# A change to a kernel

A Trainium2 kernel in raw Bass. Each change is traced through the code before it is run; then its result is given, and at the end why.

## The inputs

From the reference program:

~~~python
D_MODEL = 1024
BATCH = 1
SEQ = 256
DEPTH = 2
EPS = 1e-6
GLA_HEADS = 4
GLA_DK = 128
GLA_DV = 256
GLA_GATE_RANK = 16
GLA_GATE_TAU = 16.0
GLA_CHUNK = 64
GLA_PROJ = GLA_HEADS * (2 * GLA_DK + 2 * GLA_DV) + GLA_GATE_RANK
SWA_HEADS = 16
SWA_KV_HEADS = 4
SWA_GROUP = SWA_HEADS // SWA_KV_HEADS
SWA_HEAD_DIM = 64
SWA_WINDOW = 128
SWA_BLOCK = 128
ROT_DIM = SWA_HEAD_DIM // 4
ROPE_THETA = 500000.0
PEER_HEADS = 8
PEER_N_KEYS = 128
PEER_EXPERTS = PEER_N_KEYS * PEER_N_KEYS
PEER_TOPK = 16
PEER_QDIM = 256
PEER_BLOCK = 128
DEPTH_2 = 1
RET_HEADS = 4
RET_DK = 256
RET_DV = 256
RET_CHUNK = 128
MLA_HEADS = 8
MLA_NOPE = 128
MLA_ROPE = 64
MLA_V = 128
MLA_Q_LORA = 384
MLA_KV_LORA = 256
ATTN_BLOCK = 128
ROPE_THETA_2 = 10000.0
N_GROUPS = 4
EXPERTS_PER_GROUP = 8
TOP_K = 2
D_EXPERT = 256
RET_QK_W = RET_HEADS * RET_DK
RET_V_W = RET_HEADS * RET_DV
MLA_V_W = MLA_HEADS * MLA_V
IN_W = sum(SPLITS)
_drawn_inputs = setup_inputs
def setup_inputs(seed=0):
    out = dict(first_inputs(seed))
    for name, value in second_inputs(seed + 1).items():
        if name != "x":
            out[name + "_2"] = value
    return out
def setup_inputs(seed=0):
    import zlib
    import numpy as np
    out = dict(_drawn_inputs(seed))
    spreads = {}
    factors = {'norm_g': 3.077,
     'gla_b_g2': 3.75,
     'gla_norm_g': 5.56,
     'kv_mod_b': 4.792,
     'kv_norm_g': 8.0,
     'swa_sinks': 6.986,
     'norm1_2': 7.397,
     'norm2_2': 4.484,
     'q_norm_2': 8.0,
     'kv_norm_2': 8.0,
     'b_grp_2': 8.0,
     'b_exp_2': 6.089,
     'final_norm_2': 2.844}
    for name, (base, spread) in spreads.items():
        noise = np.random.default_rng([zlib.crc32(name.encode()), seed]).standard_normal(out[name].shape)
        drawn = base * np.exp(spread * noise) if base else spread * noise
        out[name] = __import__('jax').numpy.asarray(drawn.astype(out[name].dtype))
    for name, factor in factors.items():
        out[name] = (out[name] * factor).astype(out[name].dtype)
    return out
~~~

## The kernel

This version passes the check below. Parts that the changes do not touch are left out, as marked.

~~~python
from contextlib import ExitStack
import numpy as np
import concourse.bass as bass
from concourse import mybir
F32 = mybir.dt.float32
F32R = mybir.dt.float32r
I32 = mybir.dt.int32
U32 = mybir.dt.uint32
ALU = mybir.AluOpType
ACT = mybir.ActivationFunctionType
AX = mybir.AxisListType
P = 128
# ... lines 13 to 15 left out
TT = T // P
# ... lines 17 to 21 left out
PH, NK, TOPK = 8, 128, 16
# ... lines 23 to 32 left out
GROUP = 4
GROUPS = T // GROUP
TABLE_TILE = NK - GROUPS
# ... lines 36 to 39 left out
N_V = NK
V_ROWS = 3 * NK // 2
# ... lines 42 to 50 left out
UP_FROM = tuple(NK - 2 * UP_ROWS * len(segs) for segs in MODS_UP)
# ... lines 52 to 62 left out
STREAM = [
    ("mod", 40),
    ("gla_gl", 1), ("gla_q", 4), ("gla_k", 4), ("gla_v", 8), ("gla_og", 8), ("gla_out", 8),
    ("peer0_q", 16), ("peer0_u", NK), ("peer0_v", 3 * NK // 2),
    ("kv_k", 4), ("kv_v", 4), ("swa_q", 8), ("swa_out", 8),
    ("peer1_q", 16), ("peer1_u", NK), ("peer1_v", 3 * NK // 2),
# ... lines 69 to 77 left out
CONSTS = [("ident", 128), ("ones", 128), ("iota", 128), ("cols", 8)]
# ... lines 79 to 84 left out
    at, out = 0, {}
# ... lines 86 to 107 left out
def shape_constants():
# ... lines 109 to 113 left out
    c["iota"] = np.tile(r, (P, 1))
# ... lines 115 to 161 left out
def block_program(nc, stream, vecs, xin, pos, wg2, subk, consts, consts_g, consts_s, consts2, consts_e, out):
    ctx = ExitStack()
    with ctx:
# ... lines 165 to 180 left out
        route = mean[:, 0:3, :]
# ... lines 182 to 185 left out
        hot1 = hT[:, 4:8, :].rearrange("p s (k n) -> p (s k) n", k=2)
        hot2 = a_parts[:, :, :, :].rearrange("p x a t -> p (x a t)").rearrange("p (s n) -> p s n", n=P)
# ... lines 188 to 190 left out
        ARENA = NK * T
# ... lines 192 to 197 left out
        bank = [ctx.enter_context(nc.psum_tensor(f"bank{i}", [P, 512], F32)) for i in range(8)]
# ... lines 199 to 203 left out
        ident, ones, iota = C("ident"), C("ones"), C("iota")
        one_col = C("cols")[:, 4:5]
# ... lines 206 to 217 left out
        def sem(name):
            if name not in sems:
                sems[name] = ctx.enter_context(nc.semaphore(name))
            return sems[name]
# ... lines 222 to 286 left out
        R.subk = ph(2 * NK).rearrange("p (f n) -> p f n", f=2)
        R.q = ph(16 * T).rearrange("p (j t) -> p j t", j=16)
        R.s = ph(TT * 16 * NK).rearrange("p (a g n) -> p a g n", a=2, g=16)
        R.s2 = ph(16 * NK).rearrange("p (g n) -> p g n", g=16)
# ... lines 291 to 303 left out
        W = arena[:, 0:NK * T].rearrange("p (i t) -> p i t", i=NK)
# ... lines 305 to 363 left out
        E.upto, E.before = rope_c[:, 0:NE], rope_c[:, NE:2 * NE]
# ... lines 365 to 376 left out
        E.first = rounded("e_first", 18 * CH, CH).rearrange("p (a s) -> p a s", a=2)
# ... lines 378 to 407 left out
        def v_used(sp, n, c, it=0):
            sp.wait_ge(sem(f"{n}_low"), it * 2 * V_FIRST + (2 * NK + 2 * (c + 1)))
# ... lines 410 to 440 left out
        def up_loads(sp, l):
# ... lines 442 to 446 left out
            for n, (lo, hi) in enumerate(MODS_UP[l]):
# ... lines 448 to 457 left out
                with sp.Fori(0, UP_ROWS // 2 - 1) as it:
# ... lines 459 to 465 left out
        def _(sp):
# ... lines 467 to 476 left out
            def loads(first, last):
                whole = (last - first) // RING
                row = main_row(first)
                with sp.Fori(0, whole) as r:
# ... lines 481 to 491 left out
            def loads_with_mods(first, last, seg, m, at):
                for i in range(first, last):
                    load(i)
                    for _ in range(at.count(i)):
# ... lines 496 to 498 left out
            def v_loads(l):
# ... lines 500 to 505 left out
                for c in range(RING):
                    sp.wait_ge(sem(f"{n}_low"), 2 * (NK - RING + c + 1))
# ... lines 508 to 522 left out
                with sp.Fori(0, N_V // V_FIRST - 2) as it:
# ... lines 524 to 541 left out
            sp.wait_ge(sem("p0_gated"), NK)
# ... lines 543 to 547 left out
            sp.wait_ge(sem("p1_gated"), NK)
# ... lines 549 to 570 left out
            for u in (2, 3):
                up_load(u, bass.ds(row, 4))
            row = step_row(UP_ROW, 2)
            for u in (4, 5):
                sp.wait_ge(sem("e_first_low"), u - 3)
                up_load(u, bass.ds(row, 4))
            sp.wait_ge(sem("e_gated"), 2)
            down_load(1, bass.ds(step_row(DOWN_ROW, 1), 2))
            for p in range(3, STEPS):
                row = step_row(UP_ROW, p)
                for u in (2 * p, 2 * p + 1):
                    sp.wait_ge(sem("e_low"), u - RAWS - 1)
                    up_load(u, bass.ds(row, 4))
                row = step_row(DOWN_ROW, p - 1)
                sp.wait_ge(sem("e_down"), 2 * (p - 2))
                down_load(p - 1, bass.ds(row, 2))
# ... lines 587 to 590 left out
            down_load(STEPS - 1, bass.ds(row, 2))
# ... lines 592 to 720 left out
        def column(pe, out_col, part):
            return pe.matmul(out_col, part, one_col, start=True, stop=True)
        def mods_pe(pe, seg, g):
# ... lines 724 to 727 left out
            for i in range(8):
                part = parts[(8 * g + i - seg[0]) % len(parts)]
                column(pe, t[:, i:i + 1], part).then_inc(sem("mod_column"), 1)
# ... lines 731 to 810 left out
                for e in range(2):
                    mm = pe.matmul(t[:, 0:T], ones, G.sq[:, h % 2, e, :], start=(e == 0), stop=(e == 1))
                mm.then_inc(full_sem(f"g_ss{h}"), 1)
            for g in (3, 4):
                mods_pe(pe, MODS_GLA, g)
            project_norm(pe, "gla_out", G.o, "g_out", "0b", lambda q: (sem("g_y"), q // 2 + 1))
        def peer_pe(pe, l):
            n = f"p{l}"
            project_all(pe, f"peer{l}_q", 16, hT, f"{n}_q", f"{l}b", n)
            pe.sem_inc(sem(f"{n}_half_free"), HALVES)
            pe.wait_ge(sem("subk"), 16 * (l + 1))
            for a in range(TT):
                for h in range(PH):
                    pe.wait_ge(free_sem(f"{n}_q{2 * h + 1}"), freed(f"{n}_q{2 * h + 1}"))
                    if h == 0:
                        pe.wait_ge(free_sem(f"{n}_q15"), freed(f"{n}_q15"))
                    t = open_tile(f"{n}_s{a}{h}")
                    pe.wait_ge(free_sem(f"{n}_s{a}{h}"), freed(f"{n}_s{a}{h}") - 1)
                    for half in range(2):
                        mm = pe.matmul(t[:, half * NK:(half + 1) * NK], R.q[:, 2 * h + half, a * P:(a + 1) * P],
                                       R.subk[:, half, :], start=True, stop=True)
                    mm.then_inc(full_sem(f"{n}_s{a}{h}"), 1)
            for h in range(PH - 4, PH):
                pe.wait_ge(free_sem(f"{n}_s{TT - 1}{h}"), freed(f"{n}_s{TT - 1}{h}"))
            up_pe(pe, l, 0, ROUTE_TILE)
            pe.wait_ge(sem(f"{n}_picked"), TT)
            for a in range(TT):
                for k in range(3):
                    mm = pe.transpose(bank[4 + a][:, k * P:(k + 1) * P], R.pick[:, a, k, :], ident)
                mm.then_inc(sem("turned"), 1)
            up_pe(pe, l, ROUTE_TILE, TABLE_TILE)
            if l == 0:
                pe.sem_inc(sem("up_column"), 2)
            pe.sem_inc(sem(f"{n}_tabled"), 2)
            for half in range(2):
                first = TABLE_TILE + NK // 4 * half
                up_pe(pe, l, first, first + NK // 4, rows=(first - UP_FROM[l]) // (2 * UP_ROWS) if first >= UP_FROM[l] else None,
                      tables=GROUPS // 2 * half)
            pe.sem_inc(sem(f"{n}_parts_free"), DHALVES)
            pe.wait_ge(sem(f"{n}_applied"), GROUPS + 2)
            down_pe(pe, l)
            pe.wait_ge(sem("mods"), l + 1)
            act_y, dve_y = sem(f"{n}_ysb"), sem(f"{n}_ysb_dve")
# ... lines 854 to 859 stand in the diff
                mm = pe.matmul(bank[4 + k % 2][:, s * P:(s + 1) * P], hot2[:, slot_, :].bitcast(F32), hot1[:, slot_, :],
                               start=True, stop=True)
            mm.then_inc(sem(f"{n}_tabled"), 1)
        def up_pe(pe, l, first, last, rows=None, tables=None):
            n = f"p{l}"
            with pe.Fori(0, (last - first) // 4) as it:
                for k in range(4):
                    if tables is not None:
                        table_pe(pe, n, it, k, tables)
                        pe.wait_ge(sem(f"{n}_gated_tile"), it * 4 + (tables + k + 1))
                    for j in range(2):
                        half = 2 * k + j
                        pe.wait_ge(sem(f"{n}_low"), it * 8 + (2 * first + half + 1))
                        w = w_parts[half % HALVES]
                        for q in range(4):
                            ws = slice(q * P, (q + 1) * P)
                            for i, (wp, hp) in enumerate(((0, 0), (0, 1), (1, 0))):
                                mm = pe.matmul(bank[k][:, 0:T], w[:, wp, ws], h_parts[:, hp, 4 * j + q, :],
                                               start=(j == 0 and q == 0 and i == 0),
                                               stop=(j == 1 and q == 3 and i == 2))
                                if j == 0 and q == 0 and i == 0:
                                    mm.then_inc(ring_free, 1)
                        mm.then_inc(sem(f"{n}_half_free"), 1)
                    if rows is not None and k % 2:
                        i = k // 2
                        pe.wait_ge(sem("up_made"), it * 2 + (UP_DONE[l] + UP_ROWS * rows + i + 1))
                        column(pe, bank[7][:, bass.ds(it * 2 + (UP_ROWS * rows + i), 1)], up_part(i)).then_inc(sem("up_column"), 1)
        def down_pe(pe, l):
            n = f"p{l}"
            for b in range(4, 8):
                if b == 7:
                    pe.wait_ge(sem("up_rows"), l + 1)
                pe.matmul(bank[b][:, 0:384], C("cols")[0:1, 5:6].broadcast_to([1, P]), cst[0:1, 0:384],
                          start=True, stop=False, skip_group_check=True)
                pe.matmul(bank[b][:, 384:512], C("cols")[0:1, 5:6].broadcast_to([1, P]), cst[0:1, 0:P],
                          start=False, stop=False, skip_group_check=True)
            with pe.Fori(0, NK // 16) as it:
                for k in range(16):
                    for e in range(2):
                        half = 2 * k + e
                        pe.wait_ge(sem(f"{n}_low"), it * 32 + (2 * NK + half + 1))
                        if e == 0:
# ... lines 902 to 908 left out
                    if k % 4 == 3:
                        m = k // 4
                        pe.wait_ge(sem("mod_made"), it * 4 + (mod_number(MODS_DOWN[l][0]) + m + 1))
                        column(pe, bank[0][:, bass.ds(it * 4 + m, 1)], mod_parts(MODS_DOWN[l])[m]).then_inc(sem("mod_column"), 1)
# ... lines 913 to 1241 left out
        def squares_act(act, u, tile=None, split=None):
            log_table(act)
            for c in range(DC):
# ... lines 1245 to 1250 left out
                if u == "mid":
                    act.activation(M.sq2[:, c, :], xT[:, c, :], ACT.Square, scale=V("fing")[:, c:c + 1])\
# ... lines 1253 to 1274 left out
        def root_act(act, u, r):
# ... lines 1276 to 1279 left out
            else:
                act.wait_ge(sem("square_sum"), NORMS.index(u) + 1)
                act.activation(r, bank[7][:, 0:T], ACT.Ln, scale=1.0 / D, bias=eps_col).then_inc(signal("norm_ln"), 1)
            act.wait_ge(sem("norm_ln"), signalled("norm_ln"))
            act.activation(r, r, ACT.Exp, scale=-0.5).then_inc(sem("norm_root"), 1)
        def shift_act(act, u, shifts, dst=None, chunks=range(DC)):
            dst = hT if dst is None else dst
            for c in chunks:
                act.wait_ge(sem("norm_scaled"), scaled(u, c))
                act.activation(dst[:, c, :], dst[:, c, :], ACT.Identity, bias=shifts[:, c:c + 1]).then_inc(sem("norm_result"), 1)
# ... lines 1290 to 1305 left out
        def gla_act(act):
# ... lines 1307 to 1312 left out
            act.activation(G.e, G.e, ACT.Sigmoid, scale=-1.0).then_inc(signal("g_act"), 1)
# ... lines 1314 to 1316 left out
            for nh in range(2):
                for a in range(TT):
                    copy_act(act, G.v[:, a, nh * 512:(nh + 1) * 512], f"g_v{nh}{a}", lambda t: t[:, :])
            for c in range(8):
                copy_act(act, G.og[:, c, :], f"g_og{c}", func=ACT.Silu)
            for h in range(GH):
                copy_act(act, G.kt[:, h, :, :], f"g_kt{h}", lambda t: t[:, 0:T].rearrange("p (b k) -> p b k", b=2))
            log_table(act)
            for h in range(GH):
                act.wait_ge(sem("g_o"), h + 1)
                if h >= 2:
                    act.wait_ge(full_sem(f"g_ss{h - 2}"), filled(f"g_ss{h - 2}"))
                act.activation(G.sq[:, h % 2, :, :], bank[4 + h][:, :].rearrange("p (e t) -> p e t", e=2),
                                         ACT.Square).then_inc(signal("g_sq"), 1)
                act.wait_ge(sem("g_sq"), signalled("g_sq"))
            pairs = [bank[4 + i][:, :].rearrange("p (h t) -> p h t", h=2) for i in range(2)]
            for i, r in enumerate(pairs):
                act.wait_ge(sem("norm_mean"), MEANS.index(f"g{i}") + 1)
                act.activation(r, mean[:, 2 * i:2 * i + 2, :], ACT.Ln).then_inc(signal("norm_ln"), 1)
            for i, r in enumerate(pairs):
                act.wait_ge(sem("norm_ln"), signalled("norm_ln") - 1 + i)
                act.activation(r, r, ACT.Exp, scale=-0.5).then_inc(sem("norm_root"), 1)
        def peer_act(act, l):
            n = f"p{l}"
            evict_split(act, evictions(act, f"peer{l}_q", f"{n}_q", lambda j: R.q[:, j, :], 16))
            base = MO[f"peer{l}_u"][0]
            def high(i_k, count, landing, table):
                slot_ = (table + i_k) % RING
                act.wait_ge(landed[slot_], landing)
                for j in range(2):
                    half = 2 * i_k + j
                    act.wait_ge(sem(f"{n}_half_free"), count + (j + 1))
                    act.activation(w_parts[half % HALVES][:, 0, :], ring[slot_][:, j * 512:(j + 1) * 512],
                                   ACT.Copy).then_inc(sem(f"{n}_high"), 1)
            def gelu(i, k, count, out=None):
                act.wait_ge(sem(f"{n}_half_free"), HALVES + count)
                act.activation(W[:, i, :] if out is None else out, bank[k][:, 0:T], ACT.Gelu).then_inc(sem(f"{n}_gelu"), 1)
            def tile_at(i):
                return 16 * ((base + i) // RING + 1)
            for a in range(TT):
                for h in range(PH):
                    copy_act(act, R.s[:, a, 2 * h:2 * h + 2, :], f"{n}_s{a}{h}",
                             lambda t: t[:, 0:2 * NK].rearrange("p (g n) -> p g n", g=2))
# ... lines 1360 to 1365 stand in the diff
                    high((k + 3) % 8, it * 16 + 2 * (k + 3), it * 32 + tile_at(k + 3), base)
            act.wait_ge(sem(f"{n}_picked"), TT)
            for i in range(ROUTE_TILE, TABLE_TILE):
                gelu(slice(i, i + 1), i % 4, 2 * (i + 1))
                if i == ROUTE_TILE:
                    act.wait_ge(sem("turned"), TT * (l + 1))
                at = TABLE_TILE + 4 * (i - ROUTE_TILE)
# ... lines 1373 to 1386 stand in the diff
                for j in range(2):
                    half = 2 * k + j
                    act.wait_ge(sem(f"{n}_parts_free"), it * 32 + (half + 1))
                    act.activation(d_parts[half % DHALVES][:, 0, :], v_slot(l, c)[:, j * 512:(j + 1) * 512],
                                   ACT.Copy).then_inc(sem(f"{n}_high"), 1)
                if k == 0:
                    act.wait_ge(sem(f"{n}_applied"), GROUPS + 2)
                if k == 1:
                    act.wait_ge(sem(f"{n}_gated_tile"), GROUPS + 4)
                if k >= 2:
                    act.wait_ge(sem(f"{n}_parts_free"), it * 32 + (DHALVES + 2 * (k - 1)))
                act.activation(a_parts[:, k % 2, 0, :], W[:, bass.ds(it * 16 + k, 1), :].rearrange("p i t -> p (i t)"),
                               ACT.Copy).then_inc(sem(f"{n}_ahigh"), 1)
            for k in range(16):
                down_high(k)
            with act.Fori(0, NK // 16 - 1) as it:
                for k in range(16, 32):
                    down_high(k, it)
            back_act(act, n)
        def back_act(act, n):
            act.wait_ge(sem("sum"), int(n[1]) + 1)
            for a in range(2):
                act.activation(B.y[:, a, :], bank[4 + a][:, :], ACT.Copy).then_inc(signal(f"{n}_ysb"), 1)
                act.wait_ge(sem(f"{n}_ysb"), signalled(f"{n}_ysb"))
        def attention_act(act, n, heads, sinks):
            for g in range(heads // HG):
                act.wait_ge(sem(f"{n}_max"), g + 1)
                gs = slice(g * HG, (g + 1) * HG)
                if sinks:
                    act.activation(A.m[:, :, gs], A.m[:, :, gs], ACT.Exp).then_inc(signal("w_sink"), 1)
                    act.wait_ge(sem("w_sink"), signalled("w_sink"))
                for h in range(g * HG, (g + 1) * HG):
                    for b, cols in ((0, slice(0, P)), (1, slice(P, 3 * P))):
                        ins = act.activation(A.p[:, h, cols], A.p[:, h, cols], ACT.Exp, bias=A.x[:, b, h:h + 1],
                                             accum_out=A.l[:, b, h:h + 1])
                    ins.then_inc(signal(f"{n}_exp"), 1)
                    act.wait_ge(sem(f"{n}_exp"), signalled(f"{n}_exp"))
        def attention_copies_act(act, n, heads, split):
            def out(h):
                act.wait_ge(full_sem(f"{n}_o{h}"), filled(f"{n}_o{h}"))
                rows, c = head_rows(h, heads)
                if h < heads // 2:
# ... lines 1429 to 1451 left out
        def mix_act(act):
# ... lines 1453 to 1461 left out
            def roots():
                act.wait_ge(sem("norm_ln"), signalled("norm_ln"))
                for r in (rs[:, :], G2.r2):
                    act.activation(r, r, ACT.Exp, scale=-0.5).then_inc(sem("norm_root"), 1)
# ... lines 1466 to 1507 left out
            act.activation(M.r, M.r, ACT.Exp, scale=-0.5).then_inc(sem("norm_root"), 1)
# ... lines 1509 to 1520 left out
        def moe_act(act):
# ... lines 1522 to 1537 left out
            for a in range(TT):
                for h in range(2):
                    tile, ds = f"e_xt{a}{h}", slice(h * 512, (h + 1) * 512)
                    act.wait_ge(full_sem(tile), filled(tile))
                    act.activation(E.xt32[:, a, ds], tile_of(tile)[:, :], ACT.Copy)
                    act.activation(E.xt[:, 0, a, ds], tile_of(tile)[:, :], ACT.Copy).then_inc(free_sem(tile), 1)
# ... lines 1544 to 1571 left out
        def _(act):
# ... lines 1573 to 1605 left out
            for r in (M.r[:, 0, :], rs[:, :]):
                act.activation(r, r, ACT.Exp, scale=-0.5).then_inc(sem("norm_root"), 1)
# ... lines 1608 to 1616 left out
        def mean_dve(dve, i, total, width, done, count):
            dve.tensor_scalar(mean[:, i, :], total, 1.0 / width, EPS, ALU.mult, ALU.add).then_inc(done, 1)
            dve.wait_ge(done, count)
# ... lines 1620 to 1653 left out
        def parts_dve(dve, n, u, src=None):
            src = hT if src is None else src
            for j in range(2):
# ... lines 1657 to 1660 left out
                dve.tensor_tensor(h_parts[:, 1, cs, :], src[:, cs, :], h_parts[:, 0, cs, :].bitcast(F32),
                                  ALU.subtract).then_inc(sem("parts"), 1)
        def attention_parts_dve(dve, n, heads, split):
# ... lines 1664 to 1667 left out
            dve.tensor_tensor(h_parts[:, 1, 0:4, :], A.o[:, 0:4, :], h_parts[:, 0, 0:4, :].bitcast(F32),
                              ALU.subtract).then_inc(sem("parts"), 1)
            for h in range(heads // 2, heads):
# ... lines 1671 to 1674 left out
                dve.tensor_tensor(h_parts[rows, 1, c, :], tile_of(f"{n}_o{h}")[rows, 0:T],
                                  h_parts[rows, 0, c, :].bitcast(F32), ALU.subtract).then_inc(free_sem(f"{n}_o{h}"), 1)
                dve.wait_ge(free_sem(f"{n}_o{h}"), freed(f"{n}_o{h}"))
            dve.sem_inc(sem("parts"), 1)
        def split_lows(dve, name, k):
            for j in range(2):
                w = split_parts(name, k, j)
                dve.wait_ge(sem("x_high"), split_half(name, k, j) + 1)
                dve.tensor_tensor(w[:, 1, :], slot(name, k)[:, j * 512:(j + 1) * 512], w[:, 0, :].bitcast(F32),
                                  ALU.subtract).then_inc(sem("x_low"), 1)
# ... lines 1685 to 1704 left out
        def first_mods_dve(dve, which):
            c_b = cact[:, 0:8].unsqueeze(2).broadcast_to([P, DC, P])
# ... lines 1707 to 1781 left out
        def gla_dve(dve):
# ... lines 1783 to 1808 left out
            dve.tensor_tensor(kd4, k4, z4[:, :, GC - 1:GC].broadcast_to([P, GH * NCH, GC]), ALU.mult).then_inc(signal("g_kd"), 1)
# ... lines 1810 to 1813 left out
            for h in range(GH):
                dve.wait_ge(full_sem(f"g_s{h}"), filled(f"g_s{h}"))
                t = tile_of(f"g_s{h}")
                dve.tensor_tensor(G.sm[:, h, :].rearrange("p (b t) -> p b t", b=2),
                                               t[:, 0:T].rearrange("p (b t) -> p b t", b=2),
                                               G.cst[:, 0:P].unsqueeze(1).broadcast_to([P, 2, P]), ALU.mult).then_inc(free_sem(f"g_s{h}"), 1)
# ... lines 1820 to 1851 left out
            for i in range(2):
# ... lines 1853 to 1861 left out
                for h in (2 * i, 2 * i + 1):
                    dve.tensor_tensor(G.o[:, 2 * h:2 * h + 2, :], G.o[:, 2 * h:2 * h + 2, :],
                                      r[:, h % 2:h % 2 + 1, :].broadcast_to([P, 2, T]), ALU.mult).then_inc(signal("g_y"), 1)
# ... lines 1865 to 1868 left out
        def up_row_dve(dve, l, row, done, j, it=0):
# ... lines 1870 to 1894 left out
        def peer_dve(dve, l):
# ... lines 1896 to 1901 left out
            dve.tensor_copy(iota16, iota[:, 0:TOPK]).then_inc(signal("dve_step"), 1)
            dve.wait_ge(sem("dve_step"), signalled("dve_step"))
            for a in range(TT):
# ... lines 1905 to 1934 left out
                dve.tensor_tensor(c4, v4[:, :, 0, :].unsqueeze(3).broadcast_to([P, PH, TOPK, TOPK]),
                                             p4[:, :, 1, :].unsqueeze(2).broadcast_to([P, PH, TOPK, TOPK]), ALU.add).then_inc(signal("dve_step"), 1)
# ... lines 1937 to 1957 left out
                dve.tensor_tensor(R.cs, R.cs, R.sum[:, 0:8].unsqueeze(2).broadcast_to([P, PH, TOPK]),
                                            ALU.subtract).then_inc(signal("dve_step"), 1)
# ... lines 1960 to 1972 left out
                dve.tensor_copy(R.cbf, R.cb.bitcast(U32)).then_inc(signal("dve_step"), 1)
                dve.wait_ge(sem("dve_step"), signalled("dve_step"))
                for f, rank in enumerate((R.caf, R.cbf)):
                    rank3 = rank.rearrange("p (h k) -> p h k", h=PH)
                    for i in range(PH // 2):
                        hs = slice(2 * i, 2 * i + 2)
                        wide = bank[4 + i % 3][:, :]
                        w4 = wide.rearrange("p (h k x) -> p h k x", h=2, k=TOPK)
                        dve.tensor_tensor(w4, rank3[:, hs, :].unsqueeze(3).broadcast_to([P, 2, TOPK, TOPK]),
                                          iota16.unsqueeze(1).unsqueeze(1).broadcast_to([P, 2, TOPK, TOPK]), ALU.is_equal)\
                           .then_inc(signal("dve_step"), 1)
                        dve.wait_ge(sem("dve_step"), signalled("dve_step"))
                        dve.tensor_tensor(w4, w4, i4[:, hs, f, :].unsqueeze(2).broadcast_to([P, 2, TOPK, TOPK]), ALU.mult)\
                           .then_inc(signal("dve_step"), 1)
                        dve.wait_ge(sem("dve_step"), signalled("dve_step"))
                        dve.tensor_reduce(R.pick[:, a, f, 2 * i * TOPK:(2 * i + 2) * TOPK],
                                          wide.rearrange("p (k x) -> p k x", x=TOPK), AX.X, ALU.add).then_inc(signal("dve_step"), 1)
                        dve.wait_ge(sem("dve_step"), signalled("dve_step"))
                w3 = weights.rearrange("p (h k) -> p h k", h=PH)
                dve.tensor_reduce(R.sum[:, 0:8], w3, AX.X, ALU.add).then_inc(signal("dve_step"), 1)
                dve.wait_ge(sem("dve_step"), signalled("dve_step"))
                dve.reciprocal(R.sum[:, 8:16], R.sum[:, 0:8]).then_inc(signal("dve_step"), 1)
                dve.wait_ge(sem("dve_step"), signalled("dve_step"))
                dve.tensor_tensor(w3, w3,
                                            R.sum[:, 8:16].unsqueeze(2).broadcast_to([P, PH, TOPK]), ALU.mult).then_inc(signal(f"{n}_picked"), 1)
                dve.wait_ge(sem(f"{n}_picked"), signalled(f"{n}_picked"))
            for a in range(TT):
                dve.wait_ge(sem("turned"), TT * l + a + 1)
                dve.tensor_copy(route[:, :, a * P:(a + 1) * P],
                                bank[4 + a][:, 0:384].rearrange("p (k t) -> p k t", k=3)).then_inc(sem(f"{n}_route"), 1)
            dve.wait_ge(sem(f"{n}_route"), TT)
            iota_p = bank[6][:, T:T + P]
            dve.tensor_copy(iota_p, iota).then_inc(signal("dve_step"), 1)
            dve.memset(W[:, TABLE_TILE + NK // 4:NK, :], 1.0).then_inc(signal("dve_step"), 1)
            dve.wait_ge(sem("dve_step"), signalled("dve_step"))
            dve.sem_inc(sem(f"{n}_applied"), 2)
            dve.sem_inc(sem(f"{n}_gated_tile"), 4)
            def row_step(first, it, k, j):
                if first >= UP_FROM[l] - TABLE_TILE:
                    i = (first + TABLE_TILE - UP_FROM[l]) // (2 * UP_ROWS)
                    up_row_dve(dve, l, k // 2, UP_DONE[l] + UP_ROWS * i, 4 * (k % 2) + j, it)
            def make_hots(first, it, k, tokens):
                at = it * 16 + GROUP * (first + k)
                if tokens[0] == 0:
                    dve.wait_ge(sem(f"{n}_tabled"), it * 4 + (first + k + 1))
                for s in tokens:
                    dve.tensor_scalar(hot1[:, GROUP * (k % 2) + s, :], iota_p, route[:, 0, bass.ds(at + s, 1)],
                                      route[:, 2, bass.ds(at + s, 1)], ALU.is_equal, ALU.mult)
# ... lines 2021 to 2028 stand in the diff
                part = W[:, :, bass.ds(it * 16 + GROUP * (first + k), GROUP)]
                dve.tensor_tensor(part, part, bank[4 + k % 2][:, :].rearrange("p (t i) -> p i t", t=GROUP), ALU.mult)\
                   .then_inc(sem(f"{n}_applied"), 1)
            def gate_tile(first, it, k, last=0):
                dve.wait_ge(sem(f"{n}_applied"), it * 4 + (first + k + 4 - last))
                dve.wait_ge(sem(f"{n}_gelu"), it * 4 + (TABLE_TILE + first + k + 1))
                part = W[:, bass.ds(it * 4 + (TABLE_TILE + first + k), 1), :].rearrange("p i t -> p (i t)")
                dve.tensor_tensor(part, part, bank[k % 4][:, 0:T], ALU.mult).then_inc(sem(f"{n}_gated_tile"), 1)
            def step(first, it, k, skip=False):
                make_hots(first, it, k, (0, 1))
                if skip and k == 1:
                    dve.wait_ge(sem(f"{n}_ones"), TABLE_TILE - ROUTE_TILE)
                if not skip or k >= 1:
                    apply_table(first, it, k - 1)
                make_hots(first, it, k, (2, 3))
                finish_hots(first, it, k)
                if not skip or k >= 2:
                    gate_tile(first, it, k - 2)
            for k in range(4):
                step(0, 0, k, True)
            for first, turns in ((4, GROUPS // 8 - 1), (GROUPS // 2, GROUPS // 8)):
                back = 1 if first == 4 else 0
                with dve.Fori(back, turns + back) as it:
                    for k in range(4):
                        step(first - 4 * back, it, k)
            apply_table(GROUPS, 0, -1)
            gate_tile(GROUPS, 0, -2)
            gate_tile(GROUPS, 0, -1, 1)
            up_rows_dve(dve, l)
            def down_low(k, it=0):
                for j in range(2):
                    half = 2 * k + j
                    dve.wait_ge(sem(f"{n}_high"), it * 32 + (2 * NK + half + 1))
                    w = d_parts[half % DHALVES]
                    dve.tensor_tensor(w[:, 1, :], v_slot(l, k)[:, j * 512:(j + 1) * 512],
                                      w[:, 0, :].bitcast(F32), ALU.subtract).then_inc(sem(f"{n}_low"), 1)
                dve.wait_ge(sem(f"{n}_ahigh"), it * 16 + (k + 1))
                dve.tensor_tensor(a_parts[:, k % 2, 1, :], W[:, bass.ds(it * 16 + k, 1), :].rearrange("p i t -> p (i t)"),
                                  a_parts[:, k % 2, 0, :].bitcast(F32), ALU.subtract).then_inc(sem(f"{n}_gated"), 1)
            for k in range(16):
                down_low(k)
            with dve.Fori(0, NK // 16 - 1) as it:
# ... lines 2071 to 2083 left out
        def softmax_dve(dve, n, heads, scale, mask, sinks):
            for g in range(heads // HG):
                gs = slice(g * HG, (g + 1) * HG)
                for h in range(g * HG, (g + 1) * HG):
                    dve.wait_ge(full_sem(f"{n}_s{h}"), filled(f"{n}_s{h}"))
                    t = tile_of(f"{n}_s{h}")
                    dve.scalar_tensor_tensor(A.p[:, h, :], t[:, 0:384], scale, mask, ALU.mult, ALU.add)\
# ... lines 2091 to 2095 left out
                if sinks is not None:
                    sk = sinks[:, gs].unsqueeze(1).broadcast_to([P, 2, HG])
# ... lines 2098 to 2101 left out
                    dve.tensor_tensor(A.m[:, :, gs], sk, A.m[:, :, gs], ALU.subtract).then_inc(sem(f"{n}_max"), 1)
# ... lines 2103 to 2159 left out
        def mix_dve(dve):
            dve.wait_ge(sem("loaded_more"), 32)
            c2 = lambda name: M.cst[:, C2O[name][0]:C2O[name][1]]
            cosb = c2("rcos").unsqueeze(1).broadcast_to([P, RH, T])
            sinb = c2("rsin").unsqueeze(1).broadcast_to([P, RH, T])
            def rotation(name, x):
# ... lines 2166 to 2178 left out
                return [ready] + [lambda args=args: product(*args) for args in (
                    (t2, x1, sinb, ALU.mult, False), (x1, x1, cosb, ALU.mult, False), (x2, x2, cosb, ALU.mult, False),
                    (x1, x1, t1, ALU.subtract, True), (x2, x2, t2, ALU.add, True))]
# ... lines 2182 to 2218 left out
            for h in range(RH):
# ... lines 2220 to 2222 left out
                dve.scalar_tensor_tensor(y, t[:, 0:T].unsqueeze(1).broadcast_to([P, 2, T]), -1.0 / 256, y,
# ... lines 2224 to 2264 left out
        def moe_dve(dve):
# ... lines 2266 to 2286 left out
            def iota_b(k):
                return iota[:, 0:k].unsqueeze(1).broadcast_to([P, TT, k])
            def bc(ap, k):
                return ap.broadcast_to([P, TT, k])
            top(E.g8)
            dve.tensor_tensor(E.oh, bc(E.if8[:, :, 0:1], NG), iota_b(NG), ALU.is_equal).then_inc(signal("dve_step"), 1)
            dve.wait_ge(sem("dve_step"), signalled("dve_step"))
            dve.tensor_tensor(E.x8, E.g8, bc(E.m8[:, :, 0:1], 8), ALU.subtract).then_inc(signal("e_gx"), 1)
# ... lines 2295 to 2297 left out
            dve.tensor_tensor(t4, l4, E.oh.unsqueeze(3).broadcast_to([P, TT, NG, EG]), ALU.mult).then_inc(signal("dve_step"), 1)
# ... lines 2299 to 2302 left out
            dve.tensor_tensor(E.w[:, :, 0:1], E.m8[:, :, 1:2], E.m8[:, :, 0:1], ALU.subtract).then_inc(signal("e_vx"), 1)
# ... lines 2304 to 2307 left out
            step(dve.tensor_tensor(E.ew, E.if8[:, :, 0:2].rearrange("p a k -> p k a").unsqueeze(3).broadcast_to([P, 2, TT, EG]),
                                   iota[:, 0:EG].unsqueeze(1).unsqueeze(1).broadcast_to([P, 2, TT, EG]), ALU.is_equal))
            for k in range(2):
                ins = dve.tensor_tensor(E.mask[:, k, :, :].rearrange("p a (g e) -> p a g e", g=NG),
                                        E.oh.unsqueeze(3).broadcast_to([P, TT, NG, EG]),
                                        E.ew[:, k, :, :].unsqueeze(2).broadcast_to([P, TT, NG, EG]), ALU.mult)
# ... lines 2314 to 2318 left out
            step(dve.tensor_tensor(E.before, E.upto, t[:, 0:NE], ALU.subtract))
            dve.tensor_tensor(E.place, t[:, NE:3 * NE].rearrange("p (a n) -> p a n", a=2),
                              E.before.unsqueeze(1).broadcast_to([P, TT, NE]), ALU.add).then_inc(free_sem("e_rank"), 1)
# ... lines 2322 to 2327 left out
            for a in range(TT):
                ins = dve.tensor_scalar(E.first[:, a, :], E.slots, E.pos[:, 0, a:a + 1], None, ALU.is_equal)
            step(ins)
            for a in range(TT):
                ins = dve.scalar_tensor_tensor(E.sort[:, a, :], E.slots, E.pos[:, 1, a:a + 1], E.first[:, a, :].bitcast(F32),
                                               ALU.is_equal, ALU.add)
            ins.then_inc(sem("e_ready"), 1)
            step(dve.tensor_tensor(E.less, E.before.unsqueeze(1).broadcast_to([P, 3, NE]),
                                   E.slots[:, P::P].unsqueeze(2).broadcast_to([P, 3, NE]), ALU.is_lt))
            step(dve.tensor_reduce(E.starts, E.less, AX.X, ALU.add))
            step(dve.tensor_tensor(E.bounds, E.starts, iota[:, 0:3], ALU.add))
            step(dve.tensor_tensor(E.past, iota[:, 0:STEPS].unsqueeze(2).broadcast_to([P, STEPS, 3]),
                                   E.bounds.unsqueeze(1).broadcast_to([P, STEPS, 3]), ALU.is_ge))
            step(dve.tensor_reduce(E.block, E.past, AX.X, ALU.add))
            step(dve.tensor_tensor(E.expert, iota[:, 0:STEPS], E.block, ALU.subtract))
# ... lines 2343 to 2371 left out
            dve.tensor_tensor(E.gdiff, E.gate[:, 0, :, :], E.gate[:, 1, :, :], ALU.subtract).then_inc(sem("e_ready"), 1)
# ... lines 2373 to 2375 left out
            def low(u):
                for i, s in enumerate((slice(0, 2), slice(2, 4))):
                    dve.wait_ge(sem("e_high"), 2 * u + i + 1)
                    ins = dve.tensor_tensor(E.hl[u % PARTED][:, 1, s, :], E.raw[:, u % RAWS, s, :],
                                            E.hl[u % PARTED][:, 0, s, :].bitcast(F32), ALU.subtract)
                ins.then_inc(sem("e_low"), 1)
            def hidden(p):
                at = dve.value_load(E.steps[0:1, GATE_AT, p:p + 1], min_val=0, max_val=BLOCKS * NE - 1)
                dve.wait_ge(sem("e_silu"), p + 1)
                if p >= 2:
                    dve.wait_ge(sem("e_turned"), p - 1)
                dve.scalar_tensor_tensor(E.hid[:, p % 2, :], E.sa[:, p % 2, :], E.slot_gate[:, bass.ds(at, 1)],
                                         bank[p % 2][:, T:2 * T], ALU.mult, ALU.mult).then_inc(sem("e_hid"), 1)
            def add_up(p):
                b = dve.value_load(E.steps[0:1, BLOCK_NO, p:p + 1], min_val=0, max_val=BLOCKS - 1)
                for e in range(2):
                    dve.wait_ge(sem("e_down"), 2 * p + e + 1)
                    if p:
                        dve.wait_ge(sem("e_summed"), 2 * (p - 1) + e + 1)
                    y = E.y[:, bass.ds(b, 1), e * 512:(e + 1) * 512].rearrange("p b d -> p (b d)")
                    dve.tensor_tensor(y, bank[4 + 2 * (p % 2) + e][:, :], y, ALU.add).then_inc(sem("e_summed"), 1)
            low(2)
            low(3)
            dve.wait_ge(sem("dve_step"), signalled("dve_step"))
            dve.wait_ge(sem("e_zeroed"), 1)
            for p in range(STEPS):
                hidden(p)
                if 2 * p + 4 < UNITS:
                    low(2 * p + 4)
                if p:
                    add_up(p - 1)
                if 2 * p + 5 < UNITS:
                    low(2 * p + 5)
            add_up(STEPS - 1)
            def y_low(c):
                cs = slice(c * P, (c + 1) * P)
                dve.wait_ge(sem("e_yhigh"), c + 1)
                dve.tensor_tensor(E.yp[1][:, :, cs], E.y[:, :, cs], E.yp[0][:, :, cs].bitcast(F32), ALU.subtract).then_inc(sem("e_ylow"), 1)
            mods_dve(dve, 19)
            for c in range(3):
                y_low(c)
            for c in range(DC):
                if c + 3 < DC:
                    y_low(c + 3)
                update_dve(dve, "e_y", mod(112 + 40), (c,))
        def peer_pool(pool, l):
            n, base = f"p{l}", MO[f"peer{l}_u"][0]
            def lows(it, k):
                for j in range(2):
                    half = 2 * k + j
                    pool.wait_ge(sem(f"{n}_high"), it * 8 + (half + 1))
# ... lines 2427 to 2434 stand in the diff
            first, j0 = (0, 2)[l], mod_number(seg[0])
            c_b = cact[:, 0:8].unsqueeze(2).broadcast_to([P, DC, P])
            c2_b = cact[:, 8:16].unsqueeze(2).broadcast_to([P, DC, P])
            for lo, hi, c in ((0, 2, c_b), (2, 8, c2_b if l else c_b)):
                with pool.Fori(0, hi - lo) as it:
                    for i in range(4):
                        j = j0 + 4 * lo + i
                        mod_pool(pool, seg, i, j, c, it)
        def moe_pool(pool):
            for a in range(TT):
                for h in range(2):
                    tile, ds = f"e_xt{a}{h}", slice(h * 512, (h + 1) * 512)
                    pool.wait_ge(free_sem(tile), freed(tile))
                    pool.tensor_tensor(E.xt[:, 1, a, ds], E.xt32[:, a, ds], E.xt[:, 0, a, ds].bitcast(F32), ALU.subtract)\
                        .then_inc(sem("e_xt_low"), 1)
            for u in range(2):
                for i, s in enumerate((slice(0, 2), slice(2, 4))):
                    pool.wait_ge(sem("e_high"), 2 * u + i + 1)
                    ins = pool.tensor_tensor(E.hl[u][:, 1, s, :], E.raw[:, u, s, :], E.hl[u][:, 0, s, :].bitcast(F32), ALU.subtract)
                ins.then_inc(sem("e_first_low"), 1)
            pool.memset(E.y[:, :, :], 0.0).then_inc(sem("e_zeroed"), 1)
            c_b = cact[:, 8:16].unsqueeze(2).broadcast_to([P, DC, P])
            for tile in ("e_xs07", "e_xs17"):
                pool.wait_ge(free_sem(tile), freed(tile))
            pool.wait_ge(sem("e_ready"), 3)
            for p in range(1, STEPS):
                at = pool.value_load(E.steps[0:1, SLOT_AT, p:p + 1], min_val=0, max_val=(BLOCKS - 1) * P)
                if p >= 2:
                    pool.wait_ge(sem("e_half"), 2 * (p - 1))
                for x in range(2):
                    ins = pool.tensor_copy(E.xb[:, p % 2, x, :, :], E.xs[x][:, :, bass.ds(at, P)])
                ins.then_inc(sem("e_block"), 1)
                if p in MOE_ROWS_AT:
                    i = MOE_ROWS_AT[p]
                    mod_pool(pool, MODS_MOE, i, mod_number(MODS_MOE[0] + i), c_b)
        def mod_pool(pool, seg, i, j, c_b, it=None):
            buf, part = mod_buffers(seg)[j % 2], mod_parts(seg)[i % len(mod_parts(seg))]
            b3 = buf.rearrange("p (k n) -> p k n", k=DC)
            step = lambda k: 3 * j + k if it is None else it * 12 + (3 * j + k)
            pool.wait_ge(mod_landed[j % 2], 16 * (j // 2 + 1) if it is None else it * 32 + 16 * (j // 2 + 1))
            pool.tensor_tensor(b3, b3, c_b, ALU.mult).then_inc(sem("mod_step"), 1)
            pool.wait_ge(sem("mod_step"), step(1))
            pool.tensor_tensor(buf[:, 0:512], buf[:, 0:512], buf[:, 512:1024], ALU.add).then_inc(sem("mod_step"), 1)
# ... lines 2478 to 2485 left out
            pool.tensor_tensor(part, buf[:, 0:P], buf[:, P:2 * P], ALU.add).then_inc(sem("mod_made"), 1)
        def mods_pool(pool, seg, c):
            c_b = cact[:, 8 * c:8 * c + 8].unsqueeze(2).broadcast_to([P, DC, P])
# ... lines 2489 to 2535 left out
def layout(x):
# ... lines 2537 to 2547 left out
    for l in range(2):
        S[f"peer{l}_q"] = slots_out_features(x["peer_w_q"][l])
        S[f"peer{l}_u"] = x["peer_u"][l].reshape(NK, P, DC, P).transpose(0, 3, 2, 1).reshape(NK, P, CH)
        v = np.empty((NK // 2, 3, P, CH), np.float32)
        v[:, :2] = x["peer_v"][l].reshape(NK // 2, 2, P, CH)
# ... lines 2553 to 2555 left out
    w = np.broadcast_to(w, (D, 2, SKV, 2, SHD))
# ... lines 2557 to 2588 left out
    rows = lambda v: np.broadcast_to(v.reshape(1, -1), (P, v.size))
# ... lines 2590 to 2596 left out
    return {
# ... lines 2598 to 2600 left out
        "pos": np.ascontiguousarray(np.broadcast_to(x["positions"].reshape(1, T), (P, T))),
        "wg2": np.ascontiguousarray(x["gla_w_g2"][0]),
        "subk": np.ascontiguousarray(x["peer_subkeys"].reshape(4, NK, P).transpose(2, 0, 1)),
# ... lines 2604 to 2617 left out
~~~

## The check

Each version is built for the chip and then run in the instruction-level simulator with its race detector on. The run must end, and the outputs must be finite and agree with the reference within bounds. A version can fail by a data race, a semaphore race, a deadlock, NaN or inf, wrong values, a read of memory that it has not written, or a refusal by the build. The simulator fills memory that was never written with NaN and refuses most reads of bytes that still belong to an earlier tile.

## Change 1, to the kernel above

~~~diff
--- before.py
+++ after.py
@@ -854,6 +854,8 @@
             back_pe(pe, n, "kv" if l == 0 else "mid", {0: ((act_y, 1), (dve_y, 1)), 2: ((act_y, 2), (dve_y, 2))})
         def table_pe(pe, n, it, k, first):
             pe.wait_ge(sem(f"{n}_hots"), it * 4 + (first + k + 1))
+            if k % 2:
+                pe.wait_ge(sem(f"{n}_hot2"), it * 2 + (first // 2 + k // 2 + 1))
             pe.wait_ge(sem(f"{n}_applied"), it * 4 + (first + k + 1))
             for s in range(GROUP):
                 slot_ = GROUP * (k % 2) + s
@@ -1360,6 +1362,12 @@
                     if a == TT - 1 and h in (2, 5):
                         high(h // 3, 2 * (h // 3), tile_at(h // 3), base)
             high(2, 4, tile_at(2), base)
+            def second_hot(count):
+                part = hot2[:, GROUP:2 * GROUP, :]
+                act.wait_ge(sem(f"{n}_diff2"), count)
+                act.activation(part, part.bitcast(F32), ACT.Abs).then_inc(sem(f"{n}_abs2"), 1)
+                act.wait_ge(sem(f"{n}_abs2"), count)
+                act.activation(part, part.bitcast(F32), ACT.Relu, scale=-1.0, bias=one_col).then_inc(sem(f"{n}_hot2"), 1)
             with act.Fori(0, ROUTE_TILE // 8) as it:
                 for k in range(8):
                     gelu(bass.ds(it * 8 + k, 1), k % 4, it * 16 + 2 * (k + 1))
@@ -1373,14 +1381,19 @@
                 act.activation(W[:, at:at + 4, :].rearrange("p i (h n) -> p (i h) n", n=P), ones.unsqueeze(1).broadcast_to([P, 8, P]),
                                ACT.Copy).then_inc(sem(f"{n}_ones"), 1)
                 high((i + 3) % 8, 2 * (i + 3), tile_at(i + 3), base)
+            second_hot(1)
             with act.Fori(TABLE_TILE // 8, NK // 8 - 1) as it:
                 for k in range(8):
                     gelu(None, k % 4, it * 16 + 2 * (k + 1), bank[k % 4][:, 0:T])
                     high((k + 3) % 8, it * 16 + 2 * (k + 3), it * 32 + tile_at(k + 3), base)
+                    if k % 2:
+                        second_hot(it * 4 + (k // 2 + 2 - TABLE_TILE // 2))
             for i in range(NK - 8, NK):
                 gelu(None, i % 4, 2 * (i + 1), bank[i % 4][:, 0:T])
                 if i + 3 < NK:
                     high((i + 3) % 8, 2 * (i + 3), tile_at(i + 3), base)
+                if i % 2 and i + 2 < NK:
+                    second_hot((i + 2 - TABLE_TILE) // 2 + 1)
             def down_high(k, it=0):
                 c = k
                 act.wait_ge(v_landed(c), it * 32 + v_landed_at(l, c))
@@ -2021,8 +2034,9 @@
                     row_step(first, it, k, s)
             def finish_hots(first, it, k):
                 at = it * 16 + GROUP * (first + k)
-                dve.tensor_tensor(hot2[:, GROUP * (k % 2):GROUP * (k % 2 + 1), :], iota_p.unsqueeze(1).broadcast_to([P, GROUP, P]),
-                                  route[:, 1, bass.ds(at, GROUP)].unsqueeze(2).broadcast_to([P, GROUP, P]), ALU.is_equal)                   .then_inc(sem(f"{n}_hots"), 1)
+                if k % 2 == 0:
+                    dve.tensor_tensor(hot2[:, 0:GROUP, :], iota_p.unsqueeze(1).broadcast_to([P, GROUP, P]),
+                                      route[:, 1, bass.ds(at, GROUP)].unsqueeze(2).broadcast_to([P, GROUP, P]), ALU.is_equal)                       .then_inc(sem(f"{n}_hots"), 1)
             def apply_table(first, it, k):
                 dve.wait_ge(sem(f"{n}_tabled"), it * 4 + (first + k + 3))
                 dve.wait_ge(sem(f"{n}_gated_tile"), it * 4 + (first + k + 3))
@@ -2427,8 +2441,17 @@
                     w = w_parts[half % HALVES]
                     pool.tensor_tensor(w[:, 1, :], ring[(base + k) % RING][:, j * 512:(j + 1) * 512],
                                        w[:, 0, :].bitcast(F32), ALU.subtract).then_inc(sem(f"{n}_low"), 1)
-            with pool.Fori(0, NK // 4) as it:
+            with pool.Fori(0, TABLE_TILE // 4) as it:
                 for k in range(4):
+                    lows(it, k)
+            pool.wait_ge(sem(f"{n}_route"), TT)
+            with pool.Fori(TABLE_TILE // 4, NK // 4) as it:
+                for k in range(4):
+                    if k % 2:
+                        pool.wait_ge(sem(f"{n}_tabled"), it * 4 + (k + 1 - TABLE_TILE))
+                        pool.tensor_tensor(hot2[:, GROUP:2 * GROUP, :], iota.unsqueeze(1).broadcast_to([P, GROUP, P]),
+                                           route[:, 1, bass.ds(it * 16 + GROUP * (k - TABLE_TILE), GROUP)].unsqueeze(2)
+                                           .broadcast_to([P, GROUP, P]), ALU.subtract).then_inc(sem(f"{n}_diff2"), 1)
                     lows(it, k)
             pool.wait_ge(sem(f"{n}_applied"), GROUPS + 2)
             seg = MODS_DOWN[l]
~~~

### Trace

1. The diff in order.
   - `table_pe`: for odd k, PE also waits on a new semaphore `{n}_hot2`. The wait on `{n}_hots` keeps its count for every k.
   - `peer_act`: new `second_hot`, an Abs and a Relu over `hot2[:, 4:8, :]`, with semaphores `{n}_diff2`, `{n}_abs2`, `{n}_hot2`.
   - `peer_act`: calls to it before the Fori, at odd k inside it, and at odd i with `i + 2 < NK`.
   - `finish_hots`: the DVE write of `hot2`, with its `{n}_hots` increment, now happens only for even k (slots 0..3).
   - `peer_pool`: the loop is split at TABLE_TILE, with a wait on `{n}_route`. Odd k gets a subtract into `hot2[:, 4:8, :]`, incrementing `{n}_diff2`.

2. Constants. GROUP = 4, T = 256, GROUPS = 64, TABLE_TILE = 64, NK = 128, TT = 2. The ACT ones fill starts at tile 64 with 4 tiles per i, and the memset starts at W tile 96. Eight steps up to i = 63 fit that, which gives ROUTE_TILE = 56 (its definition is left out).

3. Pool counts. The first loop runs it = 0..15, tiles 0..63, and the second it = 16..31. At it = 16, k = 1 the wait is `tabled >= 64 + (1 + 1 - 64) = 2`, and the route columns start at 16*16 + 4*(1 - 64) = 4. That is group 1, as intended. At k = 3 it waits for 4 and starts at 12. At it = 24, k = 1 the wait is 34 and the start is 132, group 33. At it = 31, k = 3 the wait is 64 and the start is 252, so columns 252..255, inside T. The indices are right.

4. Does Pool write slots 4..7 while they are still read? Group 3 needs tabled 4, that is the initial 2 plus groups 0 and 1. The increment sits on the last matmul of the group, and the TensorE page of the Trainium skill says matmuls complete in program order. Group 1's readers are therefore finished. Closed by `pool.wait_ge(sem(f"{n}_tabled"), it * 4 + (k + 1 - TABLE_TILE))`.

5. Are operands legal and written? Pool reads `iota` and `route`, a view of `mean`, both used as SBUF tensors; it does not read `iota_p`, which is in bank 6. Both `route` copies are covered by `pool.wait_ge(sem(f"{n}_route"), TT)`. ACT waits on `diff2` before Abs and on `abs2` before Relu. For integer d, 1 - |d| clipped at 0 is 1 only at d = 0, so the values match is_equal if `one_col` holds 1 (its fill is left out).

6. ACT counts. `second_hot(1)` precedes the Fori. The Fori runs it = 8..14. At it = 8, k = 1 the count is 32 + (0 + 2 - 32) = 2; k = 3, 5, 7 give 3, 4, 5. At it = 14, k = 7 the count is 56 + 3 + 2 - 32 = 29. In the tail, i = 121 gives (123 - 64)//2 + 1 = 30, i = 123 gives 31, and i = 125 gives 32; i = 127 is excluded. In total there are 32, against 32 Pool differences. Closed.

7. Can `second_hot(1)` block itself? Pool must first do `lows` for tile 64, which needs its high halves. ACT issues those at i = 61 through `high((i + 3) % 8, ...)`, before `second_hot(1)`. Tabled 2 comes from PE's `pe.sem_inc(sem(f"{n}_tabled"), 2)` after tile 63, and tile 63 needs only work already issued. This start closes.

8. `{n}_hot2` on PE. At it = 0, first = 0, k = 1 the wait is 0 + 0 + 1 = 1, and k = 3 waits for 2. In the second half first = 32, so k = 1 waits for 17. At the end, it = 7, k = 3 waits for 14 + 16 + 1 + 1 = 32. This matches the 32 increments.

9. `{n}_hots`. PE waits `pe.wait_ge(sem(f"{n}_hots"), it * 4 + (first + k + 1))`, so groups 0, 1, 2, 3 need 1, 2, 3, 4. Which instructions increment it? In `finish_hots` the increment is attached to the `tensor_tensor` under `if k % 2 == 0:`. The `tensor_scalar` in `make_hots` ends at `ALU.is_equal, ALU.mult)` with no `then_inc`, and the next line is the `row_step` call. Before the change `finish_hots` alone gave one per group, which fits PE's count exactly. After it, groups 0 and 2 give one each, and group 1 gives none.

10. Could the missing count arrive late from group 2? Run `step` by hand, with `tabled` = 2 from PE, `applied` = 2 and `gated_tile` = 4.
    - k = 0: DVE waits tabled 1, writes hot1 0..3 and hot2 0..3, and `hots` = 1.
    - PE k = 0: needs hots 1 and applied 1. The matmuls complete and tabled = 3.
    - k = 1 on DVE: waits tabled 2 and writes hot1 slots 4 and 5. After the ones, `apply_table(0, 0, 0)` waits tabled 3 and gated_tile 3, both met, and applied = 3. Slots 6 and 7 follow. `finish_hots` issues nothing, so `hots` stays 1.
    - PE k = 1: `table_pe` is called before the matmuls of that tile and waits for hots 2.
    - k = 2 on DVE: `make_hots(..., (0, 1))` waits tabled 3, which is met. Then `apply_table(first, it, 1)` waits tabled 0 + (0 + 1 + 3) = 4.
    - Tabled 4 is group 1's increment on PE, behind the wait for hots 2.
    - The next `hots` increment is in `finish_hots(…, 2)`, which stands after that `apply_table` in `step`.
    The cycle is PE waiting for hots 2, DVE waiting for tabled 4, each behind the other in its own queue.

11. Does another engine break the cycle? Pool touches `diff2` and `low`, ACT touches `abs2` and `hot2`, and neither raises `hots` or `tabled` in the printed lines. The `tabled` increments are PE's own. `row_step` leads to `up_row_dve`, whose body is left out. In the first steps its condition is `first >= UP_FROM[l] - TABLE_TILE`, and its visible arguments concern the mod row, not hots. Nothing printed supplies the second increment.

12. Is any fault met earlier? Up to this point Pool has written slots 4..7 once, ACT has turned them in place behind semaphores, and PE has read only slots 0..3. The old contents of `a_parts` stand behind tabled 2, PE's signal after tile 63. So no unordered access appears first.

13. Weighing. The new Pool and ACT chain is consistently counted. The certain fault is the `{n}_hots` count: one increment per two groups against a wait per group. It closes a cycle in layer 0 at group 1, on every schedule. The forecast is a deadlock, with PE at hots 2 and DVE at tabled 4.

Verdict before the run: it deadlocks (chance of passing: 3 in 100).

### Result

The version deadlocked.

~~~text
DeadlockException: Deadlock detected!
simulate(): machine quiescent with 6 timeline(s) still parked — deadlock:
  Core 0: DVE waits for PE, PE waits for DVE.
  The program has branches, so an instruction said to be still to come may never run.
  Core 0: DVE is stuck at I-17580 (EventSemaphore, just before kernel.py:2044): p0_tabled (Sem165) is 3 and must be >= 4. PE I-4096 (Matmult, kernel.py:862) adds 1 on each pass of its loop, and PE is stuck in that loop at I-23899; 7 more instructions would add to it.
  Core 0: PE is stuck at I-23899 (FusedRegOps, just before kernel.py:862): p0_hots (Sem166) is 1 and must be >= 2. DVE I-17588 (TensorTensor, kernel.py:2038) would add 1, but comes 6 instructions after I-17580, where DVE is stuck; 4 more instructions would add to it.
  Core 0: ACT is stuck at I-11742 (Activation, kernel.py:1351): p0_half_free (Sem160) is 134 and must be >= 135. PE I-4114 (Matmult, kernel.py:879) adds 1 on each pass of its loop, and PE is stuck in that loop at I-23899; 15 more instructions would add to it.
  Core 0: SP is stuck at I-23632 (FusedRegOps, just before kernel.py:446): ring_free (Sem104) is 133 and must be >= 134. PE I-4103 (Matmult, kernel.py:879) adds 1 on each pass of its loop, and PE is stuck in that loop at I-23899; 151 more instructions would add to it.
  Core 0: PL is stuck at I-23995 (FusedRegOps, just before kernel.py:2452): p0_tabled (Sem165) is 3 and must be >= 4. PE I-4096 (Matmult, kernel.py:862) adds 1 on each pass of its loop, and PE is stuck in that loop at I-23899; 7 more instructions would add to it.
~~~

## Trying a fix

Steps 9 and 10 found it: PE holds p0_hots at 1, needing 2, and DVE holds p0_tabled at 3, needing 4. Odd groups need their own increment, on DVE's last hot1 write; merely lowering PE's count would leave odd hot1 slots unordered.

~~~diff
--- before.py
+++ after.py
@@ -2030,6 +2030,8 @@
                     dve.wait_ge(sem(f"{n}_tabled"), it * 4 + (first + k + 1))
                 for s in tokens:
-                    dve.tensor_scalar(hot1[:, GROUP * (k % 2) + s, :], iota_p, route[:, 0, bass.ds(at + s, 1)],
-                                      route[:, 2, bass.ds(at + s, 1)], ALU.is_equal, ALU.mult)
+                    ins = dve.tensor_scalar(hot1[:, GROUP * (k % 2) + s, :], iota_p, route[:, 0, bass.ds(at + s, 1)],
+                                            route[:, 2, bass.ds(at + s, 1)], ALU.is_equal, ALU.mult)
+                    if k % 2 and s == GROUP - 1:
+                        ins.then_inc(sem(f"{n}_hots"), 1)
                     row_step(first, it, k, s)
             def finish_hots(first, it, k):
~~~

Each odd group now raises hots once, after its fourth hot1 write, so PE's counts 1 to 64 are all met. The Pool and ACT chain for group g + 2 asks only for group g's table, finished before the tile whose Gelu precedes second_hot, so no new cycle appears. The remaining risk is a fault the deadlock hid in the in-place Abs and Relu, or in the left-out one_col; a pass is likely. Chance of passing: 87 in 100.

The patched version passed the check.

The run confirms that the added increment cures the fault and that the later `{n}_hot2` and `{n}_diff2` counts let the simulated run end; the patched version was not run on a chip. The whole change stays. "asks only for group g's table" is too narrow: Pool's `lows(it, k)` of earlier tiles stands in front too, and group 1 waits for PE's `sem_inc`. A separate semaphore for odd `hot1` writes would also do.

## Why change 1 failed

The rule comes from the code: a wait for a count needs increments that reach that count, from work that does not stand behind that wait. Before the change the write in `finish_hots` stood behind each group's `hot1` writes in DVE's queue, so its one increment vouched for both halves. A chip would hang too (not run): the page "Debugging Trainium Hangs" of the Trainium skill names an unsatisfiable set of semaphore waits as a cause.

The trace in hindsight. The forecast was right. Step 9 decided it and step 10 closed the cycle; both hold, and the message prints their values.

Step 2 infers 56 for `ROUTE_TILE`, step 5 leaves the fill of `one_col` open, and step 11 rests partly on the left-out body of `up_row_dve`. The message supports step 11: the one coming `hots` increment that it names is DVE's TensorTensor, and the others are only counted. The deadlock stops at group 1. Its message shows Pool at the wait for 4 of step 3, but says nothing on the later counts of steps 3, 6 and 8. The patched version keeps those lines and passes, which supports them and the Abs and Relu values, in the simulator only.

To carry over. When part of a producer's work moves to other engines and its instruction becomes conditional, recount every semaphore that instruction incremented: a consumer whose count still rises by one per group needs increments that reach the count of each group, from work that does not itself stand behind that same wait.
